# A change to a kernel

A Trainium2 kernel in Tile. Each change is traced through the code before it is run; then its result is given, and at the end why.

## The inputs

From the reference program:

~~~python
D_MODEL = 1024
BATCH = 1
SEQ = 256
DEPTH = 1
N_MIXERS = 2
MLSTM_HEADS = 4
MLSTM_DK = 128
MLSTM_DV = D_MODEL // MLSTM_HEADS
MLSTM_CHUNK = 128
QK_WIDTH = MLSTM_HEADS * MLSTM_DK
V_WIDTH = MLSTM_HEADS * MLSTM_DV
N_GATE_COLS = 4 * MLSTM_HEADS
MLSTM_IN_WIDTH = 2 * QK_WIDTH + 2 * V_WIDTH + N_GATE_COLS
FORGET_BIAS = 3.0
POOL_WINDOWS = (2, 4, 8, 16)
POOL_GROUPS = len(POOL_WINDOWS)
POOL_GROUP_WIDTH = D_MODEL // POOL_GROUPS
D_FF = 4 * D_MODEL
PLE_DIM = 256
N_MLSTM_LAYERS = (DEPTH + N_MIXERS - 1) // N_MIXERS
N_POOL_LAYERS = DEPTH // N_MIXERS
EPS = 1e-6
CHUNK = 64
Q_BLOCK = 128
FOX_HEADS = 8
FOX_HEAD_DIM = 64
FOX_WIDTH = FOX_HEADS * FOX_HEAD_DIM
RWKV_HEADS = 8
RWKV_HEAD_DIM = 64
RWKV_WIDTH = RWKV_HEADS * RWKV_HEAD_DIM
W_LORA = 64
A_LORA = 64
G_LORA = 128
GN_EPS = 64e-5
PEER_HEADS = 8
PEER_N_KEYS = 128
PEER_N_EXPERTS = PEER_N_KEYS * PEER_N_KEYS
PEER_HALF = 128
PEER_TOPK = 16
PEER_TOKEN_BLOCK = 128
DN_ALPHA = (2 * DEPTH) ** 0.25
LN_EPS = 1e-5
def setup_inputs(seed=0):
    out = dict(first_inputs(seed))
    for name, value in second_inputs(seed + 1).items():
        if name != "x":
            out[name + "_2"] = value
    return out
def setup_inputs(seed=0):
    import zlib
    import numpy as np
    out = dict(_drawn_inputs(seed))
    spreads = {}
    factors = {'norm_ple': 5.877,
     'ple_gate_b': 26.945,
     'fox_f_bias_2': 38.144,
     'rwkv_w2_2': 8.0,
     'rwkv_k_k_2': 37.732,
     'rwkv_k_a_2': 3.901,
     'rwkv_ln_g_2': 4.872,
     'rwkv_ln_b_2': 33.527,
     'ln1_b_2': 3.963,
     'ln2_b_2': 5.682}
    for name, (base, spread) in spreads.items():
        noise = np.random.default_rng([zlib.crc32(name.encode()), seed]).standard_normal(out[name].shape)
        drawn = base * np.exp(spread * noise) if base else spread * noise
        out[name] = __import__('jax').numpy.asarray(drawn.astype(out[name].dtype))
    for name, factor in factors.items():
        out[name] = (out[name] * factor).astype(out[name].dtype)
    return out
~~~

## The kernel

This version passes the check below. Parts that the changes do not touch are left out, as marked.

~~~python
import math
from contextlib import ExitStack
from itertools import chain
import concourse.bass as bass
import concourse.tile as tile
from concourse import mybir
from concourse._compat import with_exitstack
F = mybir.dt.float32
R = mybir.dt.float32r
BF = mybir.dt.bfloat16
I32 = mybir.dt.int32
U32 = mybir.dt.uint32
AF = mybir.ActivationFunctionType
OP = mybir.AluOpType
PSUM = bass.MemoryType.PSUM
S, D = 256, 1024
BIG = 1e30
MAN = {mybir.EngineType.DVE}
@with_exitstack
def block_kernel(ctx: ExitStack, tc: tile.TileContext, I, out):
    nc = tc.nc
    V, A, T, G = nc.vector, nc.scalar, nc.tensor, nc.gpsimd
    fixed = ctx.enter_context(tc.tile_pool(name="fixed", bufs=1))
    xap = ctx.enter_context(tc.tile_pool(name="xap", bufs=1))
    wst, xts = ExitStack(), ExitStack()
    const = ctx.enter_context(tc.tile_pool(name="const", bufs=1, side="right"))
    sm = ctx.enter_context(tc.tile_pool(name="sm", bufs=3, side="right"))
    wraw = ctx.enter_context(tc.tile_pool(name="wraw", bufs=4, side="right"))
    WF = 1056
    rings = [(wst.enter_context(tc.tile_pool(name="wsp", bufs=3, side="right")), WF)]
    turn = [0]
    xtp = xts.enter_context(tc.tile_pool(name="xtp", bufs=1, side="right"))
    psA = ctx.enter_context(tc.tile_pool(name="psA", bufs=4, space=PSUM))
    psB = ctx.enter_context(tc.tile_pool(name="psB", bufs=4, space=PSUM))
    rcx = ExitStack()
    rc = rcx.enter_context(tc.tile_pool(name="rwkv_c", bufs=1))
    b1 = ExitStack()
    res = b1.enter_context(tc.tile_pool(name="res", bufs=2))
    jkp = b1.enter_context(tc.tile_pool(name="jkp", bufs=1))
    def pa():
        return psA.tile([128, 512], F, tag="a", name="pa")
    def pb():
        return psB.tile([128, 512], F, tag="b", name="pb")
    def row_major(ap):
        return ap.rearrange("(t p) d -> p t d", p=128)
    mix_row = jkp.tile([8, 128], F, name="mix_row")
    nc.sync.dma_start(out=mix_row, in_=I["norm_mix"][0].rearrange("(k p) -> k p", p=128))
    x0 = res.tile([128, 2, D], F, tag="h", name="x0")
    def x_load(c):
        nc.sync.dma_start(out=x0[:, :, c * 512:(c + 1) * 512], in_=row_major(I["x"][0][:, c * 512:(c + 1) * 512]))
    x_load(0)
    jp = const.tile([128, 128], I32, name="jp")
    G.iota(jp, pattern=[[1, 128]], base=0, channel_multiplier=-1)
    def cmp_const(nm, src, val, op, pool=const):
        t = pool.tile([128, 128], F, name=nm)
        V.tensor_scalar(t, src, float(val), None, op0=op)
        return t
    ident = fixed.tile([128, 128], F, name="ident")
    G.tensor_scalar(ident, jp, 0.0, None, op0=OP.is_equal)
    vec_rows = {}
    vecs_raw = jkp.tile([128, 128], F, name="vecs_raw")
# ... lines 62 to 72 left out
    def bcast(src1d, n):
        return bass.AP(tensor=src1d.tensor, offset=src1d.offset, ap=[[0, 128], [1, n]])
    def row_const(nm, src1d, n, pool=const, **kw):
        t = pool.tile([128, n], F, name=nm, **kw)
        G.dma_start(out=t, in_=bcast(src1d, n))
        return t
# ... lines 79 to 82 left out
    def warm(n):
        ps = pb()
        for _ in range(n):
            T.matmul(ps[:, :128], lhsT=ident, rhs=ident, start=True, stop=True)
    warm(4)
    mix_col = const.tile([128, 8], F, name="mix_col")
    V.tensor_copy(mix_col, mix_ps[:, :8])
    vecs = const.tile([128, 128], F, name="vecs")
    def vec(nm, k):
        if nm == "norm_mix":
            return mix_col[:, k:k + 1]
        c = vec_rows[nm] + k
        return vecs[:, c:c + 1]
    bg_bc = row_const("bg_bc", I["mlstm_b_gates"][0].rearrange("a b -> (a b)"), 16)
    pgb_bc = row_const("pgb_bc", I["ple_gate_b"][0], D, res, tag="row")
    def rsqrt(v, n):
        for y in rsqrt_steps(v, n):
            pass
        return y
    def rsqrt_steps(v, n):
        t = sm.tile([128, n], I32, tag=f"rq0_{n}", name="rq0")
        V.tensor_scalar(t, v.bitcast(I32), 1, None, op0=OP.logical_shift_right)
        yi = sm.tile([128, n], I32, tag=f"rq1_{n}", name="rq1")
        V.tensor_scalar(yi, t, -1.0, float(0x5F3759DF), op0=OP.mult, op1=OP.add)
        y = yi.bitcast(F)
        hv = sm.tile([128, n], F, tag=f"rq2_{n}", name="rq2")
        V.tensor_scalar(hv, v, -0.5, None, op0=OP.mult)
        for it in range(3):
            a = sm.tile([128, n], F, tag=f"rq3_{n}", name="rq3")
# ... lines 112 to 117 left out
            y2 = sm.tile([128, n], F, tag=f"rq4_{n}", name="rq4")
# ... lines 119 to 121 left out
    def rms_stats(h, eps=1e-6, n=D):
        ss = sm.tile([128, 2], F, tag="ss", name="ss")
        for t in range(2):
            junk = jkp.tile([128, D], BF, tag="junk", name="junk")
            A.activation(out=junk, in_=h[:, t], func=AF.Square, accum_out=ss[:, t:t + 1])
        v = sm.tile([128, 2], F, tag="ssv", name="ssv")
        V.tensor_scalar(v, ss, 1.0 / n, eps, op0=OP.mult, op1=OP.add)
        return rsqrt(v, 2)
    def to_T(h, tbs, gain, tag="xt", nk=8, pool=xtp, cs=None, lazy=False, bank=pb):
        x1 = pool.tile([128, nk, S], R, tag=tag + "1", name=tag + "1")
        x2 = pool.tile([128, nk, S], R, tag=tag + "2", name=tag + "2")
# ... lines 133 to 162 left out
    def wload(W, k0, kn, pieces, eng=None, tags=("w1", "w2")):
        cn = sum(n for _, n in pieces)
        raw = wraw.tile([128, WF], F, tag="raw", name="raw")
        ring, width = rings[turn[0] % len(rings)]
        turn[0] += 1
        w1, w2 = (ring.tile([128, width], R, tag=w, name="w") for w in tags)
# ... lines 169 to 177 left out
    def mm3(o, a, b, start, stop):
        (a1, a2), (b1, b2) = a, b
        T.matmul(o, lhsT=a1, rhs=b1, start=start, stop=False)
        T.matmul(o, lhsT=a1, rhs=b2, start=False, stop=False)
        T.matmul(o, lhsT=a2, rhs=b1, start=False, stop=stop)
# ... lines 183 to 207 left out
    def tok_gemm(W, c0, xt, nk=8, bank=pa, **kw):
        ps = [bank(), bank()]
        gemm(W, ((c0, 512),), xt, [(ps[t], t, t, 0, 512) for t in range(2)], nk, **kw)
        return ps
    def split_gemm(xt, load, between):
        ps, ws = [pa(), pa()], []
        for t in range(2):
            for m in range(4):
                if t == 0:
                    ws.append(load(m))
                for i in range(2):
                    k = 2 * m + i
                    ts = slice(t * 128, (t + 1) * 128)
                    mm3(ps[t], (xt[0][:, k, ts], xt[1][:, k, ts]), (ws[m][0][:, i], ws[m][1][:, i]), k == 0, k == 7)
            between(t, ps[t])
    def feat_gemm(W, pieces, xt, bank=None):
        nb = sum(n for _, n in pieces) // 128
        ps = [(bank or pa)() for _ in range((nb + 1) // 2)]
        gemm(W, pieces, xt, [(ps[n // 2][:, (n % 2) * S:(n % 2 + 1) * S], n // 2, None, n * 128, S)
                             for n in range(nb)])
        return ps
    def row_bc(col2, nm):
        ps = pb()
        for t in range(2):
            T.matmul(ps[:, t * 128:(t + 1) * 128], lhsT=col2[:, t:t + 1].to_broadcast([128, 128]),
                     rhs=ident, start=True, stop=True)
        o = jkp.tile([128, S], F, tag="rowbc", name=nm, bufs=2)
        V.tensor_copy(o, ps[:, :S])
        return o
    def logsig(src, n, m):
        ab = sm.tile([128, n, m], F, tag="ls0", name="ls0", bufs=1)
        V.scalar_tensor_tensor(ab, src, -1.0, src, op0=OP.mult, op1=OP.max)
        e = sm.tile([128, n, m], F, tag="ls1", name="ls1", bufs=1)
        A.activation(out=e, in_=ab, func=AF.Exp, scale=-1.0)
        l = sm.tile([128, n, m], F, tag="ls2", name="ls2", bufs=1)
        A.activation(out=l, in_=e, func=AF.Ln, bias=1.0)
        o = sm.tile([128, n, m], F, tag="ls3", name="ls3", bufs=1)
        V.scalar_tensor_tensor(o, src, 0.0, l, op0=OP.min, op1=OP.subtract)
        return o
    w_in = I["mlstm_w_in"][0]
    H = 4
    mx = ExitStack()
    mp = mx.enter_context(tc.tile_pool(name="mlstm", bufs=1))
    mw = mx.enter_context(tc.tile_pool(name="mlstm_w", bufs=2))
# ... lines 252 to 255 left out
    def first_pair(k0):
        if k0 == 2:
            x_load(1)
        pair(k0)
# ... lines 260 to 267 left out
    gT = mp.tile([16, S], F, name="gT")
# ... lines 269 to 272 left out
    js = jkp.tile([128, 128], I32, name="js")
# ... lines 274 to 277 left out
    ones = const.tile([128, 128], F, name="ones")
    V.memset(ones, 1.0)
    gt = mp.tile([128, 2, 16], F, name="gt")
# ... lines 281 to 283 left out
    so = mp.tile([128, 2, D], F, name="so")
    for t in range(2):
        A.activation(out=so[:, t, 512:1024], in_=ops[t], func=AF.Sigmoid, scale=rstd[:, t:t + 1])
    qT = mp.tile([128, H, S], F, name="qT")
    kT = mp.tile([128, H, S], F, name="kT")
# ... lines 289 to 304 left out
    bt = mp.tile([128, 2, 8], F, name="bt")
    V.tensor_copy(bt, bps[:, :16].rearrange("p (t c) -> p t c", t=2))
    gp = mp.tile([128, 2, 2, 8], F, name="gp")
# ... lines 308 to 316 left out
    cm = [mp.tile([8, 128 + S], F, name=f"cm{i}") for i in range(2)]
# ... lines 318 to 330 left out
    mt = mp.tile([128, 2, 8], F, name="mt")
# ... lines 332 to 335 left out
    em = mp.tile([128, 2, 8], F, name="em")
# ... lines 337 to 339 left out
    mask_f = mp.tile([128, 2, 128], F, name="mask_f")
    mask_b = mp.tile([128, 2, 128], F, name="mask_b")
# ... lines 342 to 346 left out
    for h in range(H):
# ... lines 348 to 351 left out
        for d in range(2):
# ... lines 353 to 357 left out
            e = mw.tile([128, 384], F, tag="e", name="e")
# ... lines 359 to 367 left out
            p = mp.tile([128, 384], F, name=f"pt{h}_{d}")
# ... lines 369 to 371 left out
    def pblk(h, d, s, t):
        if d == 0:
            o = t * 128 if s == 0 else 256
        else:
            o = 0 if s == 0 else 128 + t * 128
        return pt[h, d][:, o:o + 128]
    def pairs(d, t):
        return [s for s in range(2) if (s <= t if d == 0 else s >= t)]
    vt = mp.tile([128, 2, H, 257], F, name="vt")
# ... lines 381 to 386 left out
    hh = mp.tile([128, 2, D], F, name="hh")
    hs = mp.tile([128, 8], F, name="hs")
    hv = mp.tile([128, 8], F, name="hv")
    def heads(t, h0):
        for h in (h0, h0 + 1):
            nps = [pa(), pb()]
            rd = sm.tile([128, 2], F, tag="rd", name="rd")
# ... lines 394 to 405 left out
            junk = jkp.tile([128, D], BF, tag="junk", name="junk")
            c = h // 2 * 4 + t * 2 + h % 2
            A.activation(out=junk[:, :256], in_=o, func=AF.Square, accum_out=hs[:, c:c + 1])
    def head_scale(g):
        q = slice(g * 4, g * 4 + 4)
        V.tensor_scalar(hv[:, q], hs[:, q], 1.0 / 256, 1e-6, op0=OP.mult, op1=OP.add)
        return rsqrt(hv[:, q], 4)
    def gated(g, hr):
        for t in range(2):
            for i in range(2):
                hc = slice((2 * g + i) * 256, (2 * g + i + 1) * 256)
                V.scalar_tensor_tensor(hh[:, t, hc], hh[:, t, hc], hr[:, t * 2 + i:t * 2 + i + 1], so[:, t, hc],
                                       op0=OP.mult, op1=OP.mult)
# ... lines 419 to 432 left out
    h1 = res.tile([128, 2, D], F, tag="h", name="h1")
# ... lines 434 to 444 left out
    r2 = sm.tile([128, 2], F, tag="r2", name="r2", bufs=1)
    V.tensor_tensor(r2, rstd, rstd, op=OP.mult)
    with tc.tile_pool(name="mlp", bufs=2) as lp:
        acc = [[pa() for c in range(2)] for t in range(2)]
        def hidden(n0):
            p4 = feat_gemm(I["mlp_w1"][0], ((n0 * 128, 512),), xt, pb)
            s1 = lp.tile([128, 4, S], R, tag="s1", name="s1")
            s2 = lp.tile([128, 4, S], R, tag="s2", name="s2")
            for q in range(2):
                rl = lp.tile([128, 512], F, tag="rl", name="rl")
                A.activation(out=rl, in_=p4[q], func=AF.Relu)
                sq = lp.tile([128, 512], F, tag="sq", name="sq")
# ... lines 457 to 463 left out
        mask4 = rc.tile([128, 2, 2, 128], BF, name="mask4")
# ... lines 465 to 467 left out
        pidx = lp.tile([128, 128], I32, name="pidx", bufs=1)
        G.iota(pidx, pattern=[[0, 128]], base=0, channel_multiplier=1)
        jidx = lp.tile([128, 128], I32, name="jidx", bufs=1)
        G.iota(jidx, pattern=[[1, 128]], base=0, channel_multiplier=0)
        lvl = rc.tile([128, 7, 128], BF, name="lvl")
        for b in range(7):
            xi = lp.tile([128, 128], I32, name="xi", bufs=1)
            xj = lp.tile([128, 128], I32, name="xj", bufs=1)
            V.tensor_scalar(xi, pidx, b, None, op0=OP.logical_shift_right)
            V.tensor_scalar(xj, jidx, b, None, op0=OP.logical_shift_right)
            xf = lp.tile([128, 128], F, name="xf", bufs=1)
            V.tensor_tensor(xf, xi, xj, op=OP.subtract)
            V.tensor_scalar(xj, xj, 1, None, op0=OP.bitwise_and)
            xg = lp.tile([128, 128], F, name="xg", bufs=1)
            V.tensor_scalar(xg, xj, 0.0, None, op0=OP.is_equal)
            if b == 0:
                l0 = lp.tile([128, 128], F, name="l0", bufs=1)
# ... lines 485 to 490 left out
        hsel = rc.tile([128, 2], F, name="hsel")
# ... lines 492 to 494 left out
        dec = rc.tile([128, 129], F, name="dec")
        di = lp.tile([128, 129], I32, name="di", bufs=1)
        G.iota(di, pattern=[[1, 129]], base=0, channel_multiplier=-1)
        EH = math.exp(-0.5)
        V.tensor_scalar(dec, di, 0.0, -EH, op0=OP.is_gt, op1=OP.mult)
        dmid = rc.tile([128, 1], F, name="dmid")
        V.tensor_copy(dmid, dec[:, 64:65])
        V.tensor_scalar(dec, dec, dmid, None, op0=OP.subtract)
# ... lines 503 to 514 left out
        h2 = res.tile([128, 2, D], F, tag="h", name="h2")
# ... lines 516 to 519 left out
    ALPHA = 2.0 ** 0.25
    nf_bc = row_const("nf_bc", I["norm_final"], D, res, tag="row")
    xa = xap.tile([128, 2, D], F, name="xa")
    plx = ExitStack()
    lp = plx.enter_context(tc.tile_pool(name="ple", bufs=1))
    pr = lp.tile([128, 2, 256], F, name="pr")
    nc.sync.dma_start(out=pr, in_=row_major(I["p"][0, 0]))
    p1, p2 = to_T(pr, (0, 1), None, tag="pt", nk=2, pool=lp)
    pw = lp.tile([128, 2, D], F, name="pw")
# ... lines 529 to 535 left out
    fv = fvx.enter_context(tc.tile_pool(name="fox_v", bufs=1, side="right"))
    vF = fv.tile([128, 2, 512], F, name="vF")
    rings[:] = rings * 3 + [(wszx.enter_context(tc.tile_pool(name="wsz", bufs=2, side="right")), D)] * 2
    turn[0] = 0
    h3 = res.tile([128, 2, D], F, tag="h", name="h3")
    Wg = I["ple_gate_w"][0]
    nfs = lp.tile([128, D], F, name="nfs")
    A.activation(out=nfs, in_=nf_bc, func=AF.Copy, scale=ALPHA * math.sqrt(D))
    ss = sm.tile([128, 2, 2], F, tag="ss4", name="ss4")
    def gated(t, c, ps):
        cs = slice(c * 512, (c + 1) * 512)
        z = lp.tile([128, 512], F, tag="z", name="z", bufs=2)
        V.scalar_tensor_tensor(z, ps, rstd[:, t:t + 1], pgb_bc[:, cs], op0=OP.mult, op1=OP.add)
        yield
        A.activation(out=z, in_=z, func=AF.Sigmoid)
        V.tensor_tensor(z, z, pw[:, t, cs], op=OP.mult)
        yield
        V.tensor_tensor(h3[:, t, cs], h2[:, t, cs], z, op=OP.add)
        junk = jkp.tile([128, D], BF, tag="junk", name="junk")
        A.activation(out=junk[:, :512], in_=h3[:, t, cs], func=AF.Square, accum_out=ss[:, t, c:c + 1])
        yield
    def normed(t, ps):
        yield from gated(t, 1, ps)
        v = sm.tile([128, 1], F, tag="lnv", name="lnv")
        V.scalar_tensor_tensor(v, ss[:, t, 0:1], D * 1e-6, ss[:, t, 1:2], op0=OP.add, op1=OP.add)
        rs = rsqrt(v, 1)
        yield
        for c in range(2):
            cs = slice(c * 512, (c + 1) * 512)
            V.scalar_tensor_tensor(xa[:, t, cs], h3[:, t, cs], rs, nfs[:, cs], op0=OP.mult, op1=OP.mult)
            yield
# ... lines 567 to 572 left out
    def norm_next(t, n=1):
        for _ in range(n):
            next(norms[t], None)
    def chained(t, ps):
        norms.append(normed(t, ps))
        if t == 0:
            values_w.append(wload(I["w_in_2"][0], 0, 2, ((1024, 512),)))
            norm_next(0, 5)
        else:
            norm_next(1)
            norm_next(0)
# ... lines 584 to 590 left out
    def values_load(m):
        if m:
            values_w.append(wload(W2, 2 * m, 2, ((1024, 512),), G if m < 3 else V))
        return values_w[m]
    def values(t, ps):
        A.activation(out=vF[:, t], in_=ps, func=AF.Copy)
        if t == 0:
            norm_next(1, 9)
            for k0 in range(0, 8, 2):
                pair(k0, (1,))
# ... lines 601 to 607 left out
    m2 = mid.enter_context(tc.tile_pool(name="mid", bufs=1))
    yf1 = m2.tile([128, 4, S], R, name="yf1")
    yf2 = m2.tile([128, 4, S], R, name="yf2")
    yr = [[m2.tile([128, 4, 128], R, name=f"yr{t}{i}") for i in range(2)] for t in range(2)]
    sgp = mid.enter_context(tc.tile_pool(name="sgp", bufs=1))
    mixp = ExitStack()
    rp = mixp.enter_context(tc.tile_pool(name="rwkv", bufs=1))
    rwx = ExitStack()
    rw = rwx.enter_context(tc.tile_pool(name="rwkv_f", bufs=1))
    RB = 1544
    lo_raw = rw.tile([128, 512], F, name="lo_raw")
    A.dma_start(out=lo_raw[0:64], in_=I["rwkv_w2_2"][0])
    A.dma_start(out=lo_raw[64:128], in_=I["rwkv_a2_2"][0])
    g2 = rp.tile([128, 512], F, name="g2")
    A.dma_start(out=g2, in_=I["rwkv_g2_2"][0])
    w0_bc = rw.tile([128, 512], F, tag="vT", name="w0_bc")
    A.dma_start(out=w0_bc, in_=bcast(I["rwkv_w0_2"][0], 512))
    lng = rp.tile([128, 512], F, name="lng")
    A.dma_start(out=lng, in_=bcast(I["rwkv_ln_g_2"][0], 512))
    lnb = rp.tile([128, 512], F, name="lnb")
    A.dma_start(out=lnb, in_=bcast(I["rwkv_ln_b_2"][0], 512))
    omu = rp.tile([128, 14], F, name="omu")
    m0 = vec_rows["rwkv_mu_2"]
    V.tensor_scalar(omu, vecs[:, m0:m0 + 14], -1.0, 1.0, op0=OP.mult, op1=OP.add)
    fT = fv.tile([8, S], F, name="fT")
    fb = fv.tile([8, 1], F, name="fb")
# ... lines 634 to 650 left out
    lor = rw.tile([128, 2, S], F, name="lor")
    shifted(lor, 1536)
    kT_ = rp.tile([128, 4, S], F, name="kT_")
    shifted(kT_, 512)
    tw = rw.tile([64, S], F, name="tw")
    A.activation(out=tw, in_=lor[0:64, 0], func=AF.Tanh)
    sgl = rp.tile([128, S], F, name="sgl")
    A.activation(out=sgl, in_=lor[:, 1], func=AF.Sigmoid)
    sw = rw.tile([128, 2, 512], F, name="sw")
# ... lines 660 to 664 left out
    aT = rw.tile([128, 4, S], F, name="aT")
# ... lines 666 to 669 left out
    kn = rp.tile([128, 4, S], F, name="kn")
# ... lines 671 to 677 left out
    n2 = sm.tile([128, 16], F, tag="n2", name="n2", bufs=1)
    V.tensor_scalar(n2, ps[:, :16], 1e-24, None, op0=OP.max)
    rn = rw.tile([128, 2, 4, 128], F, tag="rT", name="rn")
# ... lines 681 to 691 left out
    rT = rw.tile([128, 4, S], F, name="rT")
    shifted(rT, 0)
    vT = rw.tile([128, 4, S], F, name="vT")
    shifted(vT, 1024)
    c2 = lambda a: a.rearrange("p (c t) -> p c t", c=2)
    AR = rp.tile([128, 4, 2, 2, 128], F, name="AR")
    sx = rp.tile([128, 4], F, name="sx")
    vtok = rp.tile([128, 2, 512], F, name="vtok")
    bktok = rp.tile([128, 2, 512], F, name="bktok")
    bps = pb()
    for f in range(4):
# ... lines 703 to 707 left out
        Pe = rw.tile([128, 2, 129], F, tag="Pe", name="Pe", bufs=2)
        Pi = rw.tile([128, 2, 129], F, tag="Pi", name="Pi", bufs=2)
# ... lines 710 to 714 left out
        V.tensor_tensor(b_, b_, a_, op=OP.mult)
        V.tensor_tensor(c2(b_), c2(b_), Pi[:, :, 1:129], op=OP.mult)
        V.tensor_scalar(a_, a_, -1.0, vec("rwkv_k_a_2", f), op0=OP.add, op1=OP.mult)
        V.scalar_tensor_tensor(a_, a_, 1.0, k_, op0=OP.add, op1=OP.mult)
# ... lines 719 to 731 left out
    bon = rp.tile([128, 2, 8], F, name="bon")
    V.tensor_copy(bon, bps[:, :16].rearrange("p (t h) -> p t h", t=2))
    foxp = ExitStack()
    fp = foxp.enter_context(tc.tile_pool(name="fox", bufs=1))
    fw = foxp.enter_context(tc.tile_pool(name="fox_w", bufs=2))
    qF = fp.tile([128, 4, S], F, name="qF")
    kF = fp.tile([128, 4, S], F, name="kF")
# ... lines 739 to 744 left out
    fl = fp.tile([128, 2, 8], F, name="fl")
# ... lines 746 to 751 left out
    cn = fp.tile([8, S], F, name="cn")
    cb = fp.tile([72, S], BF, name="cb")
# ... lines 754 to 757 left out
    for i in (1, 2):
        cq = fp.tile([8, S], BF, name=f"cq{i}")
# ... lines 760 to 763 left out
    sel = fp.tile([72, 8], BF, name="sel")
# ... lines 765 to 767 left out
    idb = fp.tile([128, 128], BF, name="idb")
    V.tensor_copy(idb, ident)
    negb = fp.tile([128, 128], BF, name="negb")
    V.tensor_scalar(negb, jp, 0.0, -BIG, op0=OP.is_gt, op1=OP.mult)
    for f in range(4):
        yps = pb()
        for h in (2 * f, 2 * f + 1):
# ... lines 775 to 781 left out
            nm = fw.tile([128, 2], F, tag="nm", name="nm")
            su = fw.tile([128, 2], F, tag="su", name="su")
            P = fw.tile([128, 384], F, tag="P", name="P")
# ... lines 785 to 796 left out
            pT = fw.tile([128, 384], F, tag="pT", name="pT")
# ... lines 798 to 807 left out
    rl_ = mixp.enter_context(tc.tile_pool(name="rwkv_l", bufs=2))
# ... lines 809 to 812 left out
    def build(g):
        MM, Y = {}, {}
        MMs[g], Ys[g] = MM, Y
        for c in range(2):
            ts = slice(c * 128, (c + 1) * 128)
            Y[c] = rl_.tile([128, 4, 128], F, tag="Y", name="Y", bufs=4)
            for h in range(4):
# ... lines 820 to 824 left out
                m = rl_.tile([128, 2, 2, 128], F, tag="MM", name="MM", bufs=16)
# ... lines 826 to 830 left out
    def inverse(g):
        MM, Y, X = MMs[g], Ys[g], {}
        for b in range(1, 7):
            for c in range(2):
# ... lines 835 to 837 left out
                X[c] = rl_.tile([128, 4, 128], F, tag="X", name="X")
                A.activation(out=X[c], in_=q4(px), func=AF.Copy)
            Wm = {}
            for c in range(2):
# ... lines 842 to 844 left out
                Wm[c] = rl_.tile([128, 4, 128], F, tag="Wm", name="Wm")
# ... lines 846 to 853 left out
    def recur(g, c, pa):
# ... lines 855 to 865 left out
        Z = rl_.tile([128, 256], F, tag="Z", name="Z")
# ... lines 867 to 870 left out
        SA = rl_.tile([128, 256], F, tag="SA", name="SA")
        A.activation(out=SA, in_=sp[:, :256], func=AF.Copy)
        if c == 0:
# ... lines 874 to 879 left out
            sn = s0s[g] = rl_.tile([128, 2, 128], F, tag="s0", name="s0", bufs=2)
# ... lines 881 to 895 left out
    def finish(g, c, yp, pa):
        gs = slice(g * 256, (g + 1) * 256)
        vt_ = vtok[:, c, gs]
        yt = rl_.tile([128, 256], F, tag="yt", name="yt")
        h4 = lambda a: a.rearrange("p (h i) -> p h i", h=4)
        bc = lambda a: a[:, :, None].to_broadcast([128, 4, 64])
        st = sm.tile([128, 4, 6], F, tag="gst", name="gst")
        ag = sm.tile([128, 4, 2], F, tag="gag", name="gag")
# ... lines 904 to 907 left out
        va = sm.tile([128, 4], F, tag="gva", name="gva")
        V.tensor_scalar(va, ag[:, :, 1], 64e-5, None, op0=OP.add)
        V.tensor_tensor(h4(yt), h4(yp[:, :256]), bc(ag[:, :, 0]), op=OP.subtract)
        V.tensor_tensor(yt, yt, lng[:, gs], op=OP.mult)
        vb_ = rl_.tile([128, 256], F, tag="gb", name="vb_")
        V.tensor_tensor(h4(vb_), h4(vt_), bc(bon[:, c, g * 4:g * 4 + 4]), op=OP.mult)
        V.tensor_tensor(vb_, vb_, lnb[:, gs], op=OP.add)
        V.tensor_tensor(h4(yt), h4(yt), bc(rsqrt(va, 4)), op=OP.mult)
        V.tensor_tensor(yt, yt, vb_, op=OP.add)
# ... lines 917 to 924 left out
        A.activation(out=yr[c][0][:, ks], in_=p3, func=AF.Copy)
        V.tensor_tensor(yr[c][1][:, ks], p3, yr[c][0][:, ks].bitcast(F), op=OP.subtract)
    sg = sgp.tile([128, 2, 2, D], F, name="sg")
    for c in range(4):
# ... lines 929 to 932 left out
    rings.append((wst.enter_context(tc.tile_pool(name="wsx", bufs=3, side="right")), D))
    def pieces(W, c0, nk):
        return [wload(W, k0, 2, ((c0, 512),)) for k0 in range(0, nk, 2)]
    def tile_gemm(ws, x12, order):
        o = pa()
        for k in order:
            w1, w2 = ws[k // 2]
            mm3(o, (x12[0][:, k], x12[1][:, k]), (w1[:, k % 2], w2[:, k % 2]), k == order[0], k == order[-1])
        return o
# ... lines 942 to 964 left out
    rings.append((wst.enter_context(tc.tile_pool(name="wsy", bufs=2, side="right")), D))
# ... lines 966 to 968 left out
    stp_ = wst.enter_context(tc.tile_pool(name="stage", bufs=4, side="right"))
    def half_T(src, c):
        ps = pb()
        for k in range(4):
            T.transpose(ps[:, k * 128:(k + 1) * 128], src[:, (4 * c + k) * 128:(4 * c + k + 1) * 128], ident)
        return ps.rearrange("p (k t) -> p k t", k=4)
    wo = [pieces(I["w_o_2"][0], 0, 8)]
    mT = []
    for t in range(2):
        h1_, h2_ = [stp_.tile([128, 8, 128], R, tag="st", name=f"st{i}") for i in range(2)]
        mT.append((h1_, h2_))
        for c in range(2):
# ... lines 981 to 986 left out
            A.activation(out=h1_[:, ks], in_=p3, func=AF.Copy)
            V.tensor_tensor(h2_[:, ks], p3, h1_[:, ks].bitcast(F), op=OP.subtract)
    mid.close()
    rcx.close()
    pe_ = ctx.enter_context(tc.tile_pool(name="peer", bufs=1))
    late = ExitStack()
    ub = ctx.enter_context(tc.tile_pool(name="ub", bufs=6))
    tk = late.enter_context(tc.tile_pool(name="topk", bufs=1))
# ... lines 995 to 998 left out
    qp = qx.enter_context(tc.tile_pool(name="query", bufs=1))
    xfx = ExitStack()
    xfp = xfx.enter_context(tc.tile_pool(name="xfp", bufs=1))
# ... lines 1002 to 1004 left out
    xF = xfp.tile([128, 8, S], F, name="xF")
    MMS = (*range(2, 48, 3), *range(50, 86, 4), *range(88, 122, 5))
    utab, vtab = I["peer_u_2"][0], I["peer_v_2"][0]
    io = pe_.tile([128, 128], F, name="io")
    G.iota(io, pattern=[[1, 128]], base=0, channel_multiplier=0, allow_small_or_imprecise_dtypes=True)
    idx_u, ex_all, gate_all, hd_all, sc_all, c_all, tr_all = ({} for _ in range(7))
    for t in range(2):
        idx_u[t] = pe_.tile([128, 128], I32, name=f"idxu{t}")
        ex_all[t] = pe_.tile([128, 2, 128], F, name=f"ex{t}")
        gate_all[t] = pe_.tile([128, 128], F, name=f"gate{t}")
        hd_all[t] = pe_.tile([128, 128], F, name=f"hd{t}")
        c_all[t] = pe_.tile([128, 128], F, name=f"c{t}")
        tr_all[t] = pe_.tile([128, 3, 128], F, name=f"tr{t}")
    sc_all[0] = qp.tile([128, 8, 2, 128], F, name="sc0")
    sc_all[1] = tk.tile([128, 8, 2, 128], F, name="sc1")
    skT = qp.tile([128, 16, 128], F, name="skT")
# ... lines 1021 to 1023 left out
    def keys(h):
        ps = pb()
        for i in range(4):
            T.transpose(ps[:, i * 128:(i + 1) * 128], skr[:, 2 * h + i], ident)
        A.activation(out=skT[:, 2 * h:2 * h + 4], in_=ps.rearrange("p (a b) -> p a b", a=4), func=AF.Copy)
# ... lines 1029 to 1031 left out
    def wq_load(c, tiles):
        for n, w in enumerate(tiles):
            wq[c, n] = w[:, :1024].rearrange("p (k c) -> p k c", k=2)
            nc.sync.dma_start(out=wq[c, n], in_=Wq[n * 256:(n + 1) * 256, c * 512:(c + 1) * 512].rearrange("(k p) c -> p k c", p=128))
    def query(h, t):
        ps = pa()
        for k in range(8):
            for j in range(2):
                w = wq[h // 2, k // 2][:, k % 2, (h % 2) * 256 + j * 128:(h % 2) * 256 + (j + 1) * 128]
                T.matmul(ps[:, j * 128:(j + 1) * 128], lhsT=w, rhs=xF[:, k, t * 128:(t + 1) * 128],
                         start=k == 0 and j == 0, stop=k == 7 and j == 1)
            if k == 3:
                yield
        q = qp.tile([128, 2, 128], F, tag="q", name="q", bufs=2)
        A.activation(out=q, in_=ps[:, :256].rearrange("p (j t) -> p j t", j=2), func=AF.Copy)
        ps = pb()
        for j in range(2):
            T.matmul(ps[:, j * 128:(j + 1) * 128], lhsT=q[:, j], rhs=skT[:, 2 * h + j], start=True, stop=True)
        A.activation(out=sc_all[t][:, h], in_=ps[:, :256].rearrange("p (j k) -> p j k", j=2), func=AF.Copy)
        yield
    x2 = xa
    bst = pe_.tile([128, 2, 2, 6], F, name="bst")
    def add_half(t, c, o):
        z = xa[:, t, c * 512:(c + 1) * 512]
        V.tensor_tensor(z, o, z, op=OP.add)
        V.bn_stats(out=bst[:, t, c], in_=z)
    def first_norm(t):
        ag = sm.tile([128, 2], F, tag="bnag", name="bnag", bufs=2)
        V.bn_aggr(out=ag, in_=bst[:, t])
        v = sm.tile([128, 1], F, tag="lnv", name="lnv")
        V.tensor_scalar(v, ag[:, 1:2], 1e-5, None, op0=OP.add)
        yield
        if t == 0:
            nm = sm.tile([128, 1], F, tag="nmu", name="nmu", bufs=2)
            V.tensor_scalar(nm, ag[:, 0:1], -1.0, None, op0=OP.mult)
        for c in range(2):
            z = xa[:, t, c * 512:(c + 1) * 512]
            g = ln["ln1_g_2"][:, c * 512:(c + 1) * 512]
            if t == 0 and c == 0:
                A.activation(out=z, in_=z, func=AF.Identity, bias=nm)
                G.tensor_tensor(z, z, g, op=OP.mult)
            else:
                V.scalar_tensor_tensor(z, z, ag[:, 0:1], g, op0=OP.subtract, op1=OP.mult)
            yield
        rs = rsqrt(v, 1)
        yield
        for c in range(2):
            z = xa[:, t, c * 512:(c + 1) * 512]
            V.scalar_tensor_tensor(z, z, rs, ln["ln1_b_2"][:, c * 512:(c + 1) * 512], op0=OP.mult, op1=OP.add)
            yield from range(3 if t else 0)
            A.activation(out=xF[:, 4 * c:4 * c + 4, t * 128:(t + 1) * 128], in_=half_T(xa[:, t], c), func=AF.Copy)
            yield
    rings = rings0
    wq_load(0, [wraw.tile([128, WF], F, tag="raw", name="raw") for _ in range(4)])
# ... lines 1086 to 1096 left out
    at0 = ctx.enter_context(tc.tile_pool(name="at0", bufs=1, side="right")).tile([128, 128, 128], F, name="AT0")
# ... lines 1098 to 1100 left out
    ux = uxx.enter_context(tc.tile_pool(name="ux", bufs=3))
    for h in (2, 4, 6):
        keys(h)
    for _ in chain(*(query(h, 0) for h in range(1, 4))):
        pass
    def top8(rows):
        for src, vals, idx in rows:
            V.max(out=vals[:, 0:8], in_=src)
            yield
        for src, vals, idx in rows:
            V.max_index(out=idx[:, 0:8], in_max=vals[:, 0:8], in_values=src)
            yield
    def next8(rows):
        rest = {}
        for i, (src, vals, idx) in enumerate(rows):
            rest[i] = tk.tile([128, src.shape[-1]], F, tag=f"rest{src.shape[-1]}", name="rest", bufs=2)
            V.match_replace(out=rest[i], in_to_replace=vals[:, 0:8], in_values=src, imm_value=-3.0e38)
            yield
        for i, (src, vals, idx) in enumerate(rows):
            V.max(out=vals[:, 8:16], in_=rest[i])
            yield
        for i, (src, vals, idx) in enumerate(rows):
            V.max_index(out=idx[:, 8:16], in_max=vals[:, 8:16], in_values=rest[i])
            yield
    ready = set()
    def places(ti, nh):
        tif = tk.tile([128, 2, 2, 16], F, tag="tif", name="tif")[:, :nh]
        V.tensor_copy(tif, ti)
        return tif
    def candidates(tv, nh, w):
        cand = tk.tile([128, 512], F, tag="cand", name="cand")[:, :nh * w * w].rearrange("p (h a b) -> p h a b", h=nh, a=w)
        for h in range(nh):
            V.tensor_tensor(cand[:, h], tv[:, h, 0, :w, None].to_broadcast([128, w, w]),
                            tv[:, h, 1, None, :w].to_broadcast([128, w, w]), op=OP.add)
        return cand
    def experts(t, h0, nh, bp, tif, a, b, w):
        n = b - a
        flat = lambda tag, m, dt=F: tk.tile([128, m], dt, tag=tag, name=tag)
        split = lambda x: x.rearrange("p j h k -> p j (h k)")
        pi = flat("pi", 64, U32)[:, :2 * nh * n].rearrange("p (j h k) -> p j h k", j=2, h=nh)
        V.tensor_scalar(pi[:, 0], bp[:, :, a:b], w.bit_length() - 1, None, op0=OP.logical_shift_right)
        yield
        V.tensor_scalar(pi[:, 1], bp[:, :, a:b], w - 1, None, op0=OP.bitwise_and)
        yield
        pf = flat("pf", 64)[:, :2 * nh * n].rearrange("p (j m) -> p j m", j=2)
        V.tensor_copy(pf, split(pi))
        yield
        oh = [flat(f"oh{j}", 512)[:, :nh * n * w] for j in range(2)]
        for j in range(2):
            V.tensor_tensor(oh[j].rearrange("p (m a) -> p m a", a=w), pf[:, j, :, None].to_broadcast([128, nh * n, w]),
                            io[:, None, 0:w].to_broadcast([128, nh * n, w]), op=OP.is_equal)
            yield
        for h in range(nh):
            for j in range(2):
                o = oh[j][:, h * n * w:(h + 1) * n * w].rearrange("p (m a) -> p m a", a=w)
                V.tensor_tensor(o, o, tif[:, h, j, None, :w].to_broadcast([128, n, w]), op=OP.mult)
                yield
        cs = slice(h0 * 16 + a, (h0 + nh - 1) * 16 + b)
        ex = ex_all[t][:, :, cs]
        for j in range(2):
            V.tensor_reduce(out=ex[:, j], in_=oh[j].rearrange("p (m a) -> p m a", a=w), op=OP.add, axis=mybir.AxisListType.X)
            yield
        V.scalar_tensor_tensor(idx_u[t][:, cs], ex[:, 0], 128.0, ex[:, 1], op0=OP.mult, op1=OP.add)
        yield
    def select(t, h0, nh, early=False):
        hs = slice(h0 * 16, (h0 + nh) * 16)
        sc = sc_all[t]
        tv = tk.tile([128, 2, 2, 16], F, tag="tv", name="tv")[:, :nh]
        ti = tk.tile([128, 2, 2, 16], U32, tag="ti", name="ti")[:, :nh]
        bs = tk.tile([128, 2, 16], F, tag="bs", name="bs")[:, :nh]
        bp = tk.tile([128, 2, 16], U32, tag="bp", name="bp")[:, :nh]
        best = lambda cand: [(cand[:, h].rearrange("p a b -> p (a b)"), bs[:, h], bp[:, h]) for h in range(nh)]
        for h in range(nh):
            rows = [(sc[:, h0 + h, j], tv[:, h, j], ti[:, h, j]) for j in range(2)]
            yield from top8(rows)
            if early:
                tif = tk.tile([128, 1, 2, 8], F, tag="tif8", name="tif8")
                V.tensor_copy(tif, ti[:, :, :, :8])
                yield from top8(best(candidates(tv, 1, 8)))
                yield from experts(t, h0, 1, bp, tif, 0, 8, 8)
                yield
            yield from next8(rows)
        tif = places(ti, nh)
        yield
        cand = candidates(tv, nh, 16)
        yield
        yield from top8(best(cand))
        yield from next8(best(cand))
        nm = tk.tile([128, 2], F, tag="nm", name="nm")[:, :nh]
        V.tensor_scalar(nm, bs[:, :, 0], -1.0, None, op0=OP.mult)
        su = tk.tile([128, 2], F, tag="su", name="su")[:, :nh]
        gate = gate_all[t][:, hs].rearrange("p (h k) -> p h k", h=nh)
        for h in range(nh):
            A.activation(out=gate[:, h], in_=bs[:, h], func=AF.Exp, bias=nm[:, h:h + 1], accum_out=su[:, h:h + 1])
        yield from experts(t, h0, nh, bp, tif, 8 if early else 0, 16, 16)
        ready.update((t, h0 + h) for h in range(nh))
        V.reciprocal(out=su, in_=su)
        yield
        V.tensor_tensor(gate, gate, su[:, :, None].to_broadcast([128, nh, 16]), op=OP.mult)
        yield
    def u_tile(t, s):
        if t:
            return ring1[0].tile([128, D], F, tag="u", name="u1", bufs=13)
        if s % 3 == 2:
            return ux.tile([128, D], F, tag="u", name="ust")
        return ub.tile([128, D], R, tag="u", name="u").bitcast(F)
    def gather(dst, tab, idx, s):
        G.indirect_dma_start(out=dst, out_offset=None, in_=tab,
                             in_offset=bass.IndirectOffsetOnAxis(ap=idx[:, s:s + 1], axis=0))
    def u_mm(t, s):
        u = u_tile(t, s)
        gather(u, utab, idx_u[t], s)
        uT, xT = ux.tile([128, D], F, tag="uT", name="uT", bufs=2), xF[:, :, :128]
# ... lines 1214 to 1223 left out
    def u_diag(o, t, s):
        jk = ub.tile([128, D], BF, tag="jk", name="jk", bufs=1)
        V.scalar_tensor_tensor(jk[:, :128], o[:, :128], 1.0, ident, op0=OP.mult, op1=OP.mult,
                               accum_out=hd_all[t][:, s:s + 1])
    def u_dot(t, s):
        u = u_tile(t, s)
        gather(u, utab, idx_u[t], s)
        jk = ub.tile([128, D], BF, tag="jk", name="jk", bufs=1)
        V.scalar_tensor_tensor(jk, u, 1.0, x2[:, t], op0=OP.mult, op1=OP.mult,
                               accum_out=hd_all[t][:, s:s + 1])
    def slots_T(t, a, i, n=128):
        ps = pb()
        T.transpose(ps[:n, :128], a, ident)
        A.activation(out=tr_all[t][:n, i], in_=ps[:n, :128], func=AF.Copy, scale=-1.0 if i == 1 else 1.0)
    def weights(t, a, b):
        c_ = c_all[t][:, a:b]
        A.activation(out=c_, in_=hd_all[t][:, a:b], func=AF.Gelu)
        V.tensor_tensor(c_, c_, gate_all[t][:, a:b], op=OP.mult)
    def spread_low(t, q):
        g = AT[t][:, q * 4:q * 4 + 4]
        for n in range(4):
            A.activation(out=g[:, n], in_=io, func=AF.Square, bias=tr_all[t][:, 1, q * 4 + n:q * 4 + n + 1])
        A.activation(out=g, in_=g, func=AF.Relu, scale=-1.0, bias=1.0)
    def spread(t, q):
        g = AT[t][:, q * 4:q * 4 + 4]
        ps = pb()
        e1 = gt_.tile([128, 4, 128], F, tag="e1", name="e1")
        both = q % 3 == 0
        if not both:
            V.tensor_tensor(e1, tr_all[t][:, 0, q * 4:q * 4 + 4, None].to_broadcast([128, 4, 128]),
                            io[:, None, :].to_broadcast([128, 4, 128]), op=OP.is_equal)
        for i in range(4):
            n = q * 4 + i
            c_ = tr_all[t][:, 2, n:n + 1]
            if both:
                V.tensor_scalar(e1[:, i], io, tr_all[t][:, 0, n:n + 1], c_, op0=OP.is_equal, op1=OP.mult)
            else:
                A.activation(out=e1[:, i], in_=e1[:, i], func=AF.Copy, scale=c_)
            T.matmul(ps[:, i * 128:(i + 1) * 128], lhsT=g[:, i], rhs=e1[:, i], start=True, stop=True)
        A.activation(out=g, in_=ps.rearrange("p (t i) -> p t i", t=4), func=AF.Copy)
    ring1 = []
    def v_load(s):
        v = u_tile(1, s)
        gather(v, vtab, idx_u[1], s)
        return v
    def v_add(s, v):
        z = x2[:, 1]
        V.scalar_tensor_tensor(z, v, c_all[1][:, s:s + 1], z, op0=OP.mult, op1=OP.add)
    def advance(gen, n=1):
        for _ in range(n):
            next(gen, None)
    def paced(gen, steps, n):
        for i in range(n):
            advance(gen, steps * (i + 1) // n - steps * i // n)
            yield
    ONE, TWO = 31, 47
    def others():
        for h in range(4, 8):
            for _ in query(h, 0):
                yield from pause(4)
        yield from first_norm(1)
        for h in range(8):
            for _ in query(h, 1):
                yield from pause(3)
    def pause(n):
        yield from range(n)
    for n, _ in enumerate(select(0, 0, 1, True)):
        if n == 40:
# ... lines 1292 to 1295 left out
    s2 = chain(select(0, 2, 1), select(0, 3, 1), *(select(0, h, 2) for h in (4, 6)), select(1, 0, 2))
    later = chain(paced(s1, ONE, 4), paced(s2, 2 * ONE, 27), paced(s2, TWO, 24), paced(s2, 2 * TWO, 58))
    due = {}
    L0 = 88
    AT = [at0]
# ... lines 1301 to 1303 left out
    for n in range(128):
# ... lines 1305 to 1309 left out
        if n in MMS:
            due[n + 5] = (u_mm(0, n), 0, n)
        else:
            u_dot(0, n)
        if n in due:
# ... lines 1315 to 1326 left out
    gt_ = ctx.enter_context(tc.tile_pool(name="onehot", bufs=2, side="right"))
    def h_tile(name):
        return wraw.tile([128, WF], F, tag="raw", name=name)[:, :D]
    ring1.append(ctx.enter_context(tc.tile_pool(name="ring1", bufs=1, side="right")))
# ... lines 1331 to 1333 left out
    def spread_next(f, it, t, *a):
        q = next(it, None)
        if q is not None:
            f(t, q, *a)
    held, to_load, to_add = {}, iter(range(128)), iter(range(128))
    def vload():
        n = next(to_load, None)
        if n is not None:
            held[n] = h_tile("w") if n % 5 in (1, 3) else ub.tile([128, D], R, tag="u", name="w").bitcast(F)
            nc.sync.dma_start(out=held[n], in_=vtab[n * 128:(n + 1) * 128, :])
    def dense():
        n = next(to_add, None)
        if n is None:
            return
        vload()
        w = held.pop(n)
        for c in range(2):
            T.matmul(acc[c], lhsT=AT[0][:, :, n], rhs=w[:, c * 512:c * 512 + 512], start=n == 0, stop=n == 127)
    s2 = chain(*(select(1, h, 2) for h in (2, 4, 6)))
    SEL, LOW, AHEAD = 64, 24, 9
    later = chain(paced(s2, TWO, 18), paced(s2, 2 * TWO, SEL - 18))
    LAST = 244
    def blocks_at(n):
        for _ in range((n - LOW) * 128 // (LAST - LOW), (n + 1 - LOW) * 128 // (LAST - LOW)):
            dense()
    for n in range(128):
# ... lines 1360 to 1372 left out
        if n == SEL:
            advance(s2, 1000)
            late.close()
            vd = ctx.enter_context(tc.tile_pool(name="vd", bufs=1))
# ... lines 1377 to 1382 left out
    st = pe_.tile([128, 2, 2, 6], F, name="st")
    o2 = out[0].rearrange("(t p) d -> t p d", p=128)
    def half_sum(c):
        z = x2[:, 0, c * 512:c * 512 + 512]
        V.scalar_tensor_tensor(z, z, ALPHA, acc[c], op0=OP.mult, op1=OP.add)
        yield
        V.bn_stats(out=st[:, 0, c], in_=z)
        yield
    def last_norm(t):
        z = x2[:, t]
        ag = sm.tile([128, 2], F, tag="bnag", name="bnag", bufs=2)
        V.bn_aggr(out=ag, in_=st[:, t])
        v = sm.tile([128, 1], F, tag="lnv", name="lnv")
        V.tensor_scalar(v, ag[:, 1:2], 1e-5, None, op0=OP.add)
        nm = sm.tile([128, 1], F, tag="nmu", name="nmu", bufs=2)
        V.tensor_scalar(nm, ag[:, 0:1], -1.0, None, op0=OP.mult)
        for c in range(2):
            cs = slice(c * 512, c * 512 + 512)
            if t and c:
                V.scalar_tensor_tensor(z[:, cs], z[:, cs], ag[:, 0:1], ln["ln2_g_2"][:, cs], op0=OP.subtract, op1=OP.mult)
            else:
                A.activation(out=z[:, cs], in_=z[:, cs], func=AF.Identity, bias=nm)
# ... lines 1405 to 1416 left out
    END = 118
# ... lines 1418 to 1431 left out
        V.bn_stats(out=st[:, 1, c], in_=x2[:, 1, c * 512:c * 512 + 512])
# ... lines 1433 to 1435 left out
_INS = ["x", "p", "norm_mix", "norm_mlp", "norm_ple", "norm_final", "mlstm_w_in", "mlstm_b_gates",
# ... lines 1437 to 1441 left out
_OUT = ((1, S, D), "float32")
def kernel(**inputs):
# ... lines 1444 to 1450 left out
    for name in _INS:
        a = _np.ascontiguousarray(inputs[name])
        arrays[f"in_{name}_dram"] = a
        args[name] = nc.dram_tensor(f"in_{name}_dram", a.shape, _mybir.dt.from_np(a.dtype), kind="ExternalInput").ap()
    out = nc.dram_tensor("out_0_dram", _OUT[0], _mybir.dt.from_np(_np.dtype(_OUT[1])), kind="ExternalOutput").ap()
# ... lines 1456 to 1460 left out
~~~

## The check

Each version is built for the chip and then run in the instruction-level simulator with its race detector on. The run must end, and the outputs must be finite and agree with the reference within bounds. A version can fail by a data race, a semaphore race, a deadlock, NaN or inf, wrong values, a read of memory that it has not written, or a refusal by the build. The simulator fills memory that was never written with NaN and refuses most reads of bytes that still belong to an earlier tile. Tile gives a tile its slot at its first write; tiles of one tag take their slots in the order in which the code first writes them, while other ready work may be reordered; a deadlock over slots is found when the kernel is built.

## Change 1, to the kernel above

~~~diff
--- before.py
+++ after.py
@@ -1007,6 +1007,8 @@
     utab, vtab = I["peer_u_2"][0], I["peer_v_2"][0]
     io = pe_.tile([128, 128], F, name="io")
     G.iota(io, pattern=[[1, 128]], base=0, channel_multiplier=0, allow_small_or_imprecise_dtypes=True)
+    iob = pe_.tile([128, 16], BF, name="iob")
+    V.tensor_copy(iob, io[:, :16])
     idx_u, ex_all, gate_all, hd_all, sc_all, c_all, tr_all = ({} for _ in range(7))
     for t in range(2):
         idx_u[t] = pe_.tile([128, 128], I32, name=f"idxu{t}")
@@ -1124,42 +1126,68 @@
             yield
     ready = set()
     def places(ti, nh):
-        tif = tk.tile([128, 2, 2, 16], F, tag="tif", name="tif")[:, :nh]
+        tif = tk.tile([128, 2, 2, 16], BF, tag="tif", name="tif")[:, :nh]
         V.tensor_copy(tif, ti)
         return tif
-    def candidates(tv, nh, w):
-        cand = tk.tile([128, 512], F, tag="cand", name="cand")[:, :nh * w * w].rearrange("p (h a b) -> p h a b", h=nh, a=w)
+    def candidates(tv, nh):
+        cand = tk.tile([128, 2, 112], F, tag="cand", name="cand")[:, :nh]
         for h in range(nh):
-            V.tensor_tensor(cand[:, h], tv[:, h, 0, :w, None].to_broadcast([128, w, w]),
-                            tv[:, h, 1, None, :w].to_broadcast([128, w, w]), op=OP.add)
+            for a0, a1, w, o in ((0, 4, 16, 0), (4, 16, 4, 64)):
+                n = (a1 - a0) * w
+                V.tensor_tensor(cand[:, h, o:o + n].rearrange("p (a b) -> p a b", b=w),
+                                tv[:, h, 0, a0:a1, None].to_broadcast([128, a1 - a0, w]),
+                                tv[:, h, 1, None, :w].to_broadcast([128, a1 - a0, w]), op=OP.add)
         return cand
+    def candidates8(tv):
+        cand = tk.tile([128, 64], F, tag="cand8", name="cand8")
+        V.tensor_tensor(cand.rearrange("p (a b) -> p a b", a=8), tv[:, 0, 0, :8, None].to_broadcast([128, 8, 8]),
+                        tv[:, 0, 1, None, :8].to_broadcast([128, 8, 8]), op=OP.add)
+        return cand[:, None, :]
     def experts(t, h0, nh, bp, tif, a, b, w):
         n = b - a
-        flat = lambda tag, m, dt=F: tk.tile([128, m], dt, tag=tag, name=tag)
-        split = lambda x: x.rearrange("p j h k -> p j (h k)")
-        pi = flat("pi", 64, U32)[:, :2 * nh * n].rearrange("p (j h k) -> p j h k", j=2, h=nh)
-        V.tensor_scalar(pi[:, 0], bp[:, :, a:b], w.bit_length() - 1, None, op0=OP.logical_shift_right)
-        yield
-        V.tensor_scalar(pi[:, 1], bp[:, :, a:b], w - 1, None, op0=OP.bitwise_and)
-        yield
-        pf = flat("pf", 64)[:, :2 * nh * n].rearrange("p (j m) -> p j m", j=2)
-        V.tensor_copy(pf, split(pi))
-        yield
-        oh = [flat(f"oh{j}", 512)[:, :nh * n * w] for j in range(2)]
-        for j in range(2):
-            V.tensor_tensor(oh[j].rearrange("p (m a) -> p m a", a=w), pf[:, j, :, None].to_broadcast([128, nh * n, w]),
-                            io[:, None, 0:w].to_broadcast([128, nh * n, w]), op=OP.is_equal)
-            yield
-        for h in range(nh):
-            for j in range(2):
-                o = oh[j][:, h * n * w:(h + 1) * n * w].rearrange("p (m a) -> p m a", a=w)
-                V.tensor_tensor(o, o, tif[:, h, j, None, :w].to_broadcast([128, n, w]), op=OP.mult)
-                yield
+        m = 2 * nh * n
+        flat = lambda tag, k, dt=F: tk.tile([128, k], dt, tag=tag, name=tag)
+        hj = lambda x: x[:, :m].rearrange("p (h j k) -> p h j k", h=nh, j=2)
+        pi, i = flat("pi", 64, U32), bp[:, :, a:b]
+        pi = hj(pi)
+        pb_ = flat("pf", 64, BF)
+        pf = hj(pb_)
+        if w == 8:
+            V.tensor_scalar(pi[:, :, 0], i, 3, None, op0=OP.logical_shift_right)
+            yield
+            V.tensor_scalar(pi[:, :, 1], i, 7, None, op0=OP.bitwise_and)
+            yield
+            V.tensor_copy(pf, pi)
+            yield
+        else:
+            pj = hj(flat("pj", 64, U32))
+            V.tensor_scalar(pi[:, :, 0], i, 4, None, op0=OP.logical_shift_right)
+            yield
+            V.tensor_scalar(pj[:, :, 0], i, 2, None, op0=OP.logical_shift_right)
+            yield
+            V.scalar_tensor_tensor(pf[:, :, 0], pj[:, :, 0], -12.0, pi[:, :, 0], op0=OP.add, op1=OP.max)
+            yield
+            V.tensor_scalar(pi[:, :, 1], i, 15, None, op0=OP.bitwise_and)
+            yield
+            V.tensor_scalar(pj[:, :, 1], i, 12, None, op0=OP.bitwise_and)
+            yield
+            V.scalar_tensor_tensor(pj[:, :, 1], i, 64.0, pj[:, :, 1], op0=OP.is_ge, op1=OP.mult)
+            yield
+            V.tensor_tensor(pf[:, :, 1], pi[:, :, 1], pj[:, :, 1], op=OP.subtract)
+            yield
+        oh = flat("oh", 1024, BF)[:, :m * w]
+        V.tensor_tensor(oh.rearrange("p (m a) -> p m a", a=w), pb_[:, :m, None].to_broadcast([128, m, w]),
+                        iob[:, None, 0:w].to_broadcast([128, m, w]), op=OP.is_equal)
+        yield
+        o = oh.rearrange("p (g k a) -> p g k a", k=n, a=w)
+        V.tensor_tensor(o, o, tif[:, :, :, None, :w].rearrange("p h j o w -> p (h j) o w").to_broadcast([128, 2 * nh, n, w]),
+                        op=OP.mult)
+        yield
         cs = slice(h0 * 16 + a, (h0 + nh - 1) * 16 + b)
         ex = ex_all[t][:, :, cs]
-        for j in range(2):
-            V.tensor_reduce(out=ex[:, j], in_=oh[j].rearrange("p (m a) -> p m a", a=w), op=OP.add, axis=mybir.AxisListType.X)
-            yield
+        V.tensor_reduce(out=ex.rearrange("p j (h k) -> p h j k", h=nh), in_=oh.rearrange("p (h j k a) -> p h j k a", h=nh, j=2, a=w),
+                        op=OP.add, axis=mybir.AxisListType.X)
+        yield
         V.scalar_tensor_tensor(idx_u[t][:, cs], ex[:, 0], 128.0, ex[:, 1], op0=OP.mult, op1=OP.add)
         yield
     def select(t, h0, nh, early=False):
@@ -1169,20 +1197,20 @@
         ti = tk.tile([128, 2, 2, 16], U32, tag="ti", name="ti")[:, :nh]
         bs = tk.tile([128, 2, 16], F, tag="bs", name="bs")[:, :nh]
         bp = tk.tile([128, 2, 16], U32, tag="bp", name="bp")[:, :nh]
-        best = lambda cand: [(cand[:, h].rearrange("p a b -> p (a b)"), bs[:, h], bp[:, h]) for h in range(nh)]
+        best = lambda cand: [(cand[:, h], bs[:, h], bp[:, h]) for h in range(nh)]
         for h in range(nh):
             rows = [(sc[:, h0 + h, j], tv[:, h, j], ti[:, h, j]) for j in range(2)]
             yield from top8(rows)
             if early:
-                tif = tk.tile([128, 1, 2, 8], F, tag="tif8", name="tif8")
+                tif = tk.tile([128, 1, 2, 8], BF, tag="tif8", name="tif8")
                 V.tensor_copy(tif, ti[:, :, :, :8])
-                yield from top8(best(candidates(tv, 1, 8)))
+                yield from top8(best(candidates8(tv)))
                 yield from experts(t, h0, 1, bp, tif, 0, 8, 8)
                 yield
             yield from next8(rows)
         tif = places(ti, nh)
         yield
-        cand = candidates(tv, nh, 16)
+        cand = candidates(tv, nh)
         yield
         yield from top8(best(cand))
         yield from next8(best(cand))
~~~

### Trace

1. Hunks in order.
 - `iob`: new [128,16] BF tile in `pe_`, copied from `io[:, :16]`.
 - `places`: `tif` becomes BF.
 - `candidates`: 112 sums per head instead of 256, tile [128,2,112], tag `cand`.
 - `candidates8`: new, 64 sums, tag `cand8`.
 - `experts`: new index decoding; layout (h j k) instead of (j h k); new tag `pj`; `pf` in BF; one `oh` of 1024 BF replaces `oh0` and `oh1`; one reduction replaces two; the number of yields changes.
 - `select`: `best` loses its flattening, `tif8` is BF, and both candidate calls change.

2. Does the cut candidate set lose a winner? Both `tv` rows are sorted. A pair (a,b) is dominated by (a+1)(b+1)-1 others, so the top 16 needs (a+1)(b+1) ≤ 16. The first block holds a=0..3 with all b. For a ≥ 4, b ≤ 2 suffices, and the second block keeps b=0..3. The early 8×8 block covers its top 8 in the same way. No winner is lost.

3. Are all candidate bytes written? Block one writes offsets 0..63 (4·16), block two 64..111 (12·4). `cand[:, h]` is [128,112], so `next8` makes tag `rest112`. The operands broadcast to [128,4,16] and [128,12,4]. `candidates8` writes 64 and returns [128,1,64], whose `[:, 0]` is [128,64]. No element of NaN filling is read.

4. Decoding at w=16, by value.
 - i=0: `pi`0=0, `pj`0-12=-12, max 0; b=0.
 - i=37: a=max(9-12,2)=2; b=5.
 - i=63: a=max(3,3)=3; b=15-0.
 - i=64: a=max(4,4)=4; b=0-0.
 - i=90: a=max(22-12,5)=10; b=10-8=2, since `i & 12` is 8 and is_ge gives 1. Check: (10-4)·4+2+64=90.
 - i=111: a=max(15,6)=15; b=15-12=3.
 The negative value exists only between op0 and op1; the Trainium skill's VectorE page gives fp32 internal compute, so it is not forced into U32. The stored U32 values are never negative.

5. Does BF lose an index? Positions are at most 15 and key numbers at most 127. All are exact in 8 significant bits, as is 0/1 times such a number. The reduction writes `ex_all`, which is F, and one nonzero term enters each sum. 127·128+127=16383 is exact in fp32. A low-precision accumulation check has no BF output to object to.

6. Shapes at nh=2, n=16: m=64, `oh` uses 64·16=1024, exactly its size. `tif` has h step 32 and j step 16, so (h j) merges to step 16, count 4, then [0,16],[1,16]. `o` is [256,4],[16,16],[1,16]. The reduction reads h,j,k,a (512,256,16,1): four free dims, within the four-pair tensor layout on the Trainium skill's SBUF page. Its output has h step 16, j step 128, k step 1, in the same order. For nh=1, n=8, m=16; `tif8` merges at step 8 and w=8 uses 128 elements. The columns `cs` are (nh-1)·16+n wide: 32, 16 or 8, each divisible by nh into n. All shapes agree.

7. Who writes before each read? At w=8, `tensor_copy(pf, pi)` follows both halves of `pi`. At w=16, `pf[:, :, 0]` follows `pi`0 and `pj`0, and `pf[:, :, 1]` follows `pi`1 and `pj`1. Together they fill `pb_[:, :m]`. `pj`'s in-place is_ge/mult has identical input and output patterns. `iob` is written before any `experts`. All of this is VectorE work on Tile tiles, and Tile adds the RAW and WAR waits; the VectorE page says DRAIN does not replace the RAW ones.

8. Old tiles under the single-slot tags: `tif8` is last read in the early `experts`, before `places`. `bp[:,0:8]` is rewritten by the full `top8`, after the early decode; the later `experts` reads 8:16 and its code is w=16 over the 112-entry indices. The early indices are decoded with w=8 over 64 entries. The two codings do not mix.

9. Space. `oh0`+`oh1` was 4096 bytes, now `oh` is 2048. `cand` 2048 becomes 896, and `rest256` 2·1024 becomes `rest112` 2·448. `cand8` and `pj` add 256 each. `tk` shrinks; `pe_` grows by 32 bytes. The full total cannot be formed from the printed lines, and the growth is small.

10. The yields pace the main loop, so they are counted. `experts` at w=16: 7+4=11, against 10 (nh=1) or 12 (nh=2). `select` nh=1: 10+2+5+11+2=30, before 29. nh=2: 20+2+10+11+2=45, before 46. `paced(s1, ONE, 4)` gives 31 ≥ 30, if `s1` is one single-head select (its definition is left out). `s2` gets 62 by trip 31, needing 60 for heads 2 and 3; 109 by trip 55, needing 105 for heads 4 and 5. Heads 6 and 7 end at 150, 41 of the 94 steps spread over 58 trips, near trip 81, before slot 96. Then 203 ≥ 195 for t=1. The second `s2` gets 47 in 18 trips, needing 45, and `advance(s2, 1000)` drains it. Every printed budget holds.

11. The early select: is `if n == 40` still met? Before: 4+2+10+1+6+2+2+3+10+2=42 yields, n=0..41. After: 4+2+7+1+6+2+2+3+11+2=40 yields, n=0..39. The branch is never entered. The build order of its body therefore changes: the body disappears. Lines 1292 to 1295 are left out, so whether it holds a definition, a needed load or only interleaved filler work cannot be read. This remains an open risk, not an established fault: a needed name or tile there would stop the build.

12. Engines: all changed operations are VectorE on SBUF, with no PSUM bank, DMA or hand-written semaphore touched. Broadcast reads are inputs only.

13. Weighing: index decoding, merged broadcast and four-dim reduction close by arithmetic. The riskiest new access is the reduction of `oh` into the permuted `ex`, closed by `"p (h j k a) -> p h j k a"` matching `"p j (h k) -> p h j k"`. The unreached n==40 branch is the main reservation and would show as a build refusal. On the printed lines, a pass is the forecast.

Verdict before the run: it passes the check (chance of passing: 69 in 100).

### Result

The version read memory that it had not written, or went out of bounds.

~~~text
RuntimeError: Attempt to read data for sbuf tensor bst_6420 (id: 1010) accessed memory that's potentially conflicting with
  - yf2_3657 (line 610, id: 598)
~~~

## Trying a fix

Step 11 found it: 40 yields give `n` 0 to 39, so `if n == 40:` never runs. Its left-out body likely holds the second token tile's `add_half` calls; without them `first_norm(1)` reads `bst[:, 1]` (message: `bst_6420`, id 1010) while those bytes still belong to `yf2_3657` (line 610, id 598).

~~~diff
--- before.py
+++ after.py
@@ -1317,5 +1317,5 @@
         yield from range(n)
     for n, _ in enumerate(select(0, 0, 1, True)):
-        if n == 40:
+        if n == 38:
             add_half(1, 0, o1[0])
     add_half(1, 1, o1[1])
~~~

Old `n == 40` was the yield after `V.reciprocal(out=su, in_=su)`, second to last of 42; of the new 40 yields, that same point is `n == 38`. The body therefore returns at its former place, before `first_norm(1)`. No tile or byte is added, and the later paced budgets hold by step 10. What remains is that lines 1292 to 1295 are unseen, and that the first failure may have hidden a wrong value in the new decoding. Chance of passing: 85 in 100.

The patched version passed the check.

The run confirms that reaching the branch again clears the fault, and it brought out no wrong value in the new decoding; the patched version was not run on a chip. The patch cures the fault and gives up nothing of the change. The try's guess of several `add_half` calls in the body was wrong: the patch's context lines show `add_half(1, 0, o1[0])` alone there, while `add_half(1, 1, o1[1])` stands after the loop and was never skipped. What was left unwritten is therefore `bst[:, 1, 0]`, half of what `first_norm(1)` reads. The literal 38 still depends on the yield count.

## Why change 1 failed

The deciding rule is that the simulator refuses most slice reads in which some byte still belongs to an earlier tile, so every byte of the slice needs a writer of the same tile that has executed; it follows from the check, the code and the message. Before the change the early `select` yielded 42 times, so `n` reached 41, and only that count protected the branch. Of the read, the message names only the tensor `bst`; the one read of it in the printed code is `V.bn_aggr(out=ag, in_=bst[:, t])`.

A chip would likely be harmed (not run): the mean and variance of the second tile would take in stale bytes, and the addition of `o1[0]` into `xa[:, 1, :512]` would be missing.

The trace in hindsight. Step 11 found the dead branch, then called it "an open risk", allowed "only interleaved filler work" and expected a stop at build; step 13 repeats that it "would show as a build refusal". That was unchecked: a skipped Python branch emits no instructions, and here, where it lost only the writes of one `add_half`, the harm showed in the run.

The printed `add_half` is the visible writer of `bst`, one (t, c) at a time, and the printed `first_norm` reads `bst[:, t]` whole. The early `select` loop stands just after `others()`, which yields from `first_norm(1)`. The dead branch should have been tested against those pending writes and should have outweighed a pass.

Step 12 is true of the edited operations but does not look at the operations that the dead branch drops. Step 13 calls the dead branch the main reservation and still forecasts a pass over it, which is the wrong weighing.

The counts in steps 4, 6 and 10 stand on recounting, as do the dominance argument of step 2 and the byte figures given in step 9.

To carry over. When a change alters how often a generator yields, recount the total against every literal trip number tested in the loop driving it. Treat a number no longer reached as a deleted body, and look for every reader of what that body wrote, such as a `bn_aggr` over the whole slice. A number still reached may now fall at another step.
